# A change to a kernel

A Trainium2 kernel in raw Bass. Each change is traced through the code before it is run; then its result is given, and at the end why.

## The inputs

From the reference program:

~~~python
D_MODEL = 1024
BATCH = 1
SEQ = 256
DEPTH = 1
SC_WIDTH = D_MODEL // 4
SC_GROUPS = 4
SC_KERNEL = 3
SB_HEAD_DIM = 64
SB_HEADS = (D_MODEL // 4) // SB_HEAD_DIM
SB_WIDTH = SB_HEADS * SB_HEAD_DIM
SB_BLOCK = 128
SSM_INNER = D_MODEL // 2
SSM_HEAD_DIM = 64
SSM_HEADS = SSM_INNER // SSM_HEAD_DIM
SSM_GROUPS = 2
SSM_STATE = 64
SSM_CONV = 4
SSM_CHUNK = 256
SSM_CONV_DIM = SSM_INNER + 2 * SSM_GROUPS * SSM_STATE
N_BRANCH = 3
FFN_HIDDEN = -(-8 * D_MODEL // (3 * 256)) * 256
NORM_EPS = 1e-6
N_MOD = 6
PROJ_SIZES = (SC_WIDTH, SC_WIDTH, SC_WIDTH,
              SB_WIDTH, SB_WIDTH, SB_WIDTH,
              SSM_INNER, SSM_CONV_DIM, SSM_HEADS,
              D_MODEL, D_MODEL, D_MODEL)
IN_PROJ = sum(PROJ_SIZES)
MIX_WIDTH = D_MODEL
ATTN_WIDTH = MIX_WIDTH // 2
POOL_WIDTH = MIX_WIDTH - ATTN_WIDTH
N_HEADS = 8
HEAD_DIM = ATTN_WIDTH // N_HEADS
DILATED_BRANCHES = ((128, 1), (512, 4), (2048, 16))
MAX_SPAN = 2048
Q_BLOCK = 128
POOL_WINDOWS = (2, 4, 8, 16)
def setup_inputs(seed=0):
    out = dict(first_inputs(seed))
    for name, value in second_inputs(seed + 1).items():
        if name != "x":
            out[name + "_2"] = value
    return out
def setup_inputs(seed=0):
    import zlib
    import numpy as np
    out = dict(_drawn_inputs(seed))
    spreads = {}
    factors = {'ssm_conv_b': 8.0,
     'ssm_d': 6.394,
     'ssm_norm_w': 4.662,
     'b_ada_2': 5.412,
     'norm1_g_2': 5.341,
     'pool_scale_2': 3.599,
     'norm2_g_2': 3.697}
    for name, (base, spread) in spreads.items():
        noise = np.random.default_rng([zlib.crc32(name.encode()), seed]).standard_normal(out[name].shape)
        drawn = base * np.exp(spread * noise) if base else spread * noise
        out[name] = __import__('jax').numpy.asarray(drawn.astype(out[name].dtype))
    for name, factor in factors.items():
        out[name] = (out[name] * factor).astype(out[name].dtype)
    return out
~~~

## The kernel

This version passes the check below. Parts that the changes do not touch are left out, as marked.

~~~python
from contextlib import ExitStack
import numpy as np
import concourse.bass as bass
from concourse import mybir
ALU = mybir.AluOpType
ACT = mybir.ActivationFunctionType
F32 = mybir.dt.float32
F32R = mybir.dt.float32r
U32 = mybir.dt.uint32
X = mybir.AxisListType.X
P = 128
D = 1024
T = 256
NT = T // P
KC = D // P
UNIT = 2048
RING = 3
# ... lines 18 to 20 left out
TOPK = 16
# ... lines 22 to 30 left out
ORDER = [("xbc", j) for j in range(3)] + [("sc", j) for j in range(3)] + [("qk", 0), ("qk", 1), ("v", 0)]
# ... lines 32 to 39 left out
AT = {name: n for n, name in enumerate(ORDER)}
UNITS = len(ORDER)
# ... lines 42 to 51 stand in the diff
    if n < LATE_AT:
        return n - EARLY_ROWS
# ... lines 54 to 62 left out
    last = EXPERTS_EACH - FEW
# ... lines 64 to 76 left out
SMALL_N = _at
def build(nc, stream, mod_w, small, x, band, final_g, experts, out):
# ... lines 79 to 85 stand in the diff
        def rounded(name, host, at, *dims):
            t = nc.alloc_sbuf_tensor_at(name, [P, int(np.prod(dims))], F32R, offset=start[host] + 4 * at)
            return cut(t, 0, *dims)
        def cut(t, at, *dims):
            n = int(np.prod(dims))
            v = t[:, at:at + n]
            if len(dims) == 2:
                return v.rearrange("p (a b) -> p a b", a=dims[0])
            if len(dims) == 3:
                return v.rearrange("p (a b c) -> p a b c", a=dims[0], b=dims[1])
            return v
        ring = sb("ring", RING * UNIT)
        mod_ring = sb("mod_ring", 2 * UNIT)
        gate_area = sb("gate_area", 24 * T)
# ... lines 100 to 104 left out
        xn = sb("xn", NT * D)[:, :].rearrange("p (t d) -> p t d", t=NT)
        hT_flat = sb("hT", KC * T)
        hT = hT_flat[:, :].rearrange("p (k t) -> p k t", k=KC)
        mT_flat = sb("mT", KC * T)
        mT = mT_flat[:, :].rearrange("p (k t) -> p k t", k=KC)
        diag = sb("diag", D)
        gate_row = sb("gate_row", D)
        spare = sb("spare", UNIT)
# ... lines 113 to 115 left out
        cols = sb("cols", 64)
        stat = sb("stat", 64)
        dtb = sb("dtb", 192)
        ps = ctx.enter_context(nc.psum_tensor("ps", [P, 8, 512], F32))
        BM, BX = 2, 7
        B3 = 3
# ... lines 122 to 124 left out
        slot = [cut(ring, s * UNIT, UNIT) for s in range(RING)]
        gates = cut(gate_area, 0, 24, T)
# ... lines 127 to 147 left out
        sc = cut(areaA, 3090, 6, T)
        cx = cut(areaA, 4626, 2, T + 2)
        ya = cut(areaA, 5142, 2, T)
        qk = cut(areaA, 5654, 4, T)
        v1 = cut(areaA, 6678, NT, T)
        zg = cut(areaA, 7190, 4, T)
        sbl = cut(areaB, 0, 4, 384)
        sba = cut(areaB, 1536, 4, 384)
# ... lines 156 to 163 left out
        hid = cut(areaA, 512, 2, T)
        hid_h, hid_l = rounded("hid_h", "areaA", 1024, 2, T), rounded("hid_l", "areaA", 512, 2, T)
# ... lines 166 to 171 stand in the diff
        band_sb = cut(areaA, 4096, NT, 4, T)
        pooled = cut(areaA, 6144, 4, T)
# ... lines 174 to 200 left out
        w_in = [sem(f"w_in{s}") for s in range(RING)]
        unit_done = sem("unit_done")
# ... lines 203 to 207 left out
        evac = sem("evac")
        diag_ready, row_mm, row_ready = sem("diag_ready"), sem("row_mm"), sem("row_ready")
        dt_mm, dt_lin, dt_exp, dt_one, dt_log, a_exp, a_ready = (
            sem("dt_mm"), sem("dt_lin"), sem("dt_exp"), sem("dt_one"), sem("dt_log"), sem("a_exp"), sem("a_ready"))
        conv_done, xbc_ready = sem("conv_done"), sem("xbc_ready")
        sb_z, sb_log, sb_lk, sb_sum, sb_arg, sb_att, sb_out, sb_y = (
            sem("sb_z"), sem("sb_log"), sem("sb_lk"), sem("sb_sum"), sem("sb_arg"), sem("sb_att"), sem("sb_out"),
# ... lines 215 to 221 left out
        res_done = sem("res_done")
        silu_done, hid_ready, hid_step = sem("silu_done"), sem("hid_ready"), sem("hid_step")
# ... lines 224 to 229 stand in the diff
        at_read = sem("at_read")
        pool_mm, pool_ev, pool_out, pool_y = sem("pool_mm"), sem("pool_ev"), sem("pool_out"), sem("pool_y")
# ... lines 232 to 241 left out
        mod_early_in = [sem(f"mod_early_in{n}") for n in range(MOD_EARLY)]
        mod_summed, mod_used, mod_read = sem("mod_summed"), sem("mod_used"), sem("mod_read")
# ... lines 244 to 246 left out
        class Steps:
# ... lines 248 to 252 left out
            def wait(self, back=0):
                self.eng.wait_ge(self.s, self.n - back)
        block = ctx.enter_context(nc.Block())
        @block.sync
        def _(sp):
            n_c, n_late = SMALL["c2"][1], SMALL["pool_w"][0]
            sp.dma_start(sm[:, 0:n_c], small[:, 0:n_c]).then_inc(c_in, 16)
            def load_pair(j):
                for m in (2 * j, 2 * j + 1):
                    sp.dma_start(mod_place(m), mod_w[m]).then_inc(mod_arrived(m)[0], 16)
            def first_load(s):
                sp.dma_start(slot[s], stream[s]).then_inc(w_in[s], 16)
            load_pair(0)
            sp.dma_start(x_sb, x).then_inc(x_in, 16)
            sp.dma_start(sm[:, n_c:n_late], small[:, n_c:n_late]).then_inc(small_in, 16)
            load_pair(1)
            load_pair(2)
            first_load(0)
# ... lines 271 to 277 stand in the diff
                    sp.wait_ge(lo_pool, RING * i + (s - RING + 1 - SPLIT0))
                else:
                    sp.wait_ge(unit_done, RING * i + (s - RING + 1))
# ... lines 281 to 287 stand in the diff
                load(edge, s, RING * edge + s >= SPLIT0 + RING)
            with sp.Fori(edge + 1, edge2) as i:
                for s in range(RING):
# ... lines 291 to 295 left out
            sp.wait_ge(out_ready, 1)
            sp.dma_start(out[0:P, :], xn[:, 0, :]).then_inc(out_done, 16)
            for b in range(2):
                sp.wait_ge(out_ready, 2 + b)
                sp.dma_start(out[P:2 * P, 512 * b:512 * b + 512], xn[:, 1, 512 * b:512 * b + 512]).then_inc(out_done, 16)
            sp.wait_ge(out_done, 48)
        @block.tensor
        def _(pe):
# ... lines 304 to 310 stand in the diff
                    if m < MOD_EARLY and not columns:
                        at = 8 * (m % 2) + 2 * (m // 2) + b
                        o = ps[:, early_bank(m // 2), at:at + 1]
                    else:
                        o = columns[b] if columns else ps[:, BM, 2 * m + b:2 * m + b + 1]
                    at = T * sum_place(m) + b * P
# ... lines 317 to 319 left out
            def mod_units(*ms):
                for m in ms:
                    pe.wait_ge(mod_summed, m + 1)
                    if m in MOD_READS:
                        pe.wait_ge(mod_read, MOD_EARLY // 2 + MOD_READS.index(m))
                    elif m in (4, 6):
                        pe.wait_ge(mod_read, (1, 3)[m // 2 - 2])
                    mod_sum_over_partitions(m)
            def gemm_T(w, bank, rhs, new=None):
                for b in range(2):
                    for k in range(KC):
                        if new is not None and b == 0:
                            hT_chunk(new, k)
                        at = (b * KC + k) * P
                        last = mm(ps[:, bank, b * T:(b + 1) * T], w[:, at:at + P], rhs[:, k, :],
                                  start=(k == 0), stop=(k == KC - 1))
                return last
# ... lines 337 to 341 left out
            def mm3(o, lhs, rhs, start, stop, **kw):
                mm(o, lhs[1], rhs[0], start=start, stop=False, **kw)
                mm(o, lhs[0], rhs[1], start=False, stop=False, **kw)
                return mm(o, lhs[0], rhs[0], start=False, stop=stop, **kw)
            hT_parts = (hT_h, hT_l)
            def gemm3_T(w, bank, new=None):
                for b in range(2):
                    for k in range(KC):
                        if new is not None and b == 0:
                            hT_chunk(new, k)
                        at = (b * KC + k) * P
# ... lines 353 to 356 left out
            def bank_free():
                n = evacs[0]
                evacs[0] += 1
# ... lines 360 to 368 stand in the diff
                    for k in range(KC):
                        last = nc.tensor.transpose(ps[:, B3 + k // 2, (k % 2) * T + t * P:(k % 2) * T + (t + 1) * P],
                                                   xn[:, t, k * P:(k + 1) * P], c_("ident"))
# ... lines 372 to 392 left out
            def wide(kind, j, lhs, late_first=False):
                w = arrived(kind, j)
                bank = B3 + 2 * (j // 2)
                for t in range(NT):
                    for k in range(4):
                        kk = 4 * (j % 2) + k
                        last = mm(ps[:, bank + t, :], lhs[:, kk, t * P:(t + 1) * P], w[:, 512 * k:512 * k + 512],
                                  start=(kk == (4 if late_first else 0)), stop=(kk == (3 if late_first else KC - 1)),
                                  skip_group_check=late_first)
                last.then_inc(unit_done, 1)
# ... lines 403 to 406 left out
            def xbc_part(j, *ks):
                w = arrived("xbc", j)
                for b in range(2):
                    for k in ks:
                        pe.wait_ge(hT_act, k + 1)
                        at = (b * KC + k) * P
                        last = mm(ps[:, (0, 1, BX)[j], b * T:(b + 1) * T], w[:, at:at + P], hT[:, k, :],
                                  start=(k == 0 and b == 0), stop=(k == KC - 1), skip_group_check=True)
                if KC - 1 in ks:
                    last.then_inc(unit_done, 1)
# ... lines 417 to 423 left out
            mod_units(6, 7)
            xbc_part(2, 2, 3, 4, 5)
# ... lines 426 to 448 stand in the diff
                q, k = qk[r, h // 2, :], qk[r, 2 + h // 2, :]
                if part == 0:
# ... lines 451 to 456 stand in the diff
            last.then_inc(sb_z, 1)
            for j in range(2):
# ... lines 459 to 465 stand in the diff
                    for h in range(4):
                        sb_scores(h, 0, False)
                        mm(ps[:, B3 + h, P:T], c_("ones"), sbl[:, h, T:T + P], start=False, stop=False)
                        mm(ps[:, B3 + h, 0:T], c_("suffix"), sbl[:, h, 0:T], start=False, stop=True)
# ... lines 470 to 481 left out
                if j == 5:
                    pe.wait_ge(a_ready, 1)
                    pe.wait_ge(x_tok_ready, NT)
                    acs = ps[:, BX, 0:16]
# ... lines 486 to 491 stand in the diff
                    pe.wait_ge(evac, 9)
                    for h in range(4):
                        r = slice(64 * (h % 2), 64 * (h % 2) + 64)
                        o = ps[r, BX, (h // 2) * T:(h // 2) * T + T]
                        mm(o, v1[:, 0, 64 * h:64 * h + 64], sba[:, h, 0:T], start=True, stop=True)
                        last = mm(o[:, P:T], v1[:, 1, 64 * h:64 * h + 64], sba[:, h, T:T + P], start=False, stop=True,
                                  skip_group_check=True)
# ... lines 499 to 501 left out
                    for h in range(8):
                        o = ps[:, B3 + h // 2, (h % 2) * T:(h % 2) * T + T]
                        mm(o, a_rep[:, h, :], sm[:, lo:lo + T], start=True, stop=True)
# ... lines 505 to 511 stand in the diff
                        r = slice(64 * g, 64 * g + 64)
                        mm(ps[:, B3 + g, 0:T], xbc[r, 4, 0:P], xbc[r, 5, :], start=True, stop=True)
                        last = mm(ps[:, B3 + g, T:T + P], xbc[r, 4, P:T], xbc[r, 5, P:T], start=True, stop=True)
                    last.then_inc(bc_mm, 1)
                if j == 8:
                    pe.wait_ge(w_ready, 16)
                    for h in range(8):
# ... lines 519 to 522 left out
                        last = mm(o[:, P:T], x_tok[:, 1, 64 * h:64 * h + 64], decay[:, h, T:T + P], start=False, stop=True,
                                  skip_group_check=True)
# ... lines 525 to 536 left out
            for j in range(4):
                if j == 1:
                    pe.wait_ge(yms, 1)
                    pe.wait_ge(evac, 23)
# ... lines 541 to 544 left out
                at = 0
# ... lines 546 to 561 left out
            def down(w, first, final):
                for f in range(2):
                    for t in range(NT):
                        for n in range(2):
                            cols_f = slice(f * D + 512 * n, f * D + 512 * n + 512)
                            last = mm3(ps[:, B3 + 2 * n + t, :],
                                       [v[:, f, t * P:(t + 1) * P] for v in (hid_h, hid_l)],
                                       [v[:, cols_f] for v in w], first and f == 0, final and f == 1,
                                       skip_group_check=True)
# ... lines 571 to 771 left out
        def _(act):
# ... lines 773 to 786 left out
            def hT_part(n):
                for k in range(KC) if n == 0 else (0, 1, 4, 5):
                    act.wait_ge(x_T, KC // 2 * n + k // 2 + 1)
                    src = ps[:, B3 + k // 2, (k % 2) * T:(k % 2) * T + T]
# ... lines 791 to 796 stand in the diff
                act.wait_ge(col_ready, 15)
                for k in range(KC):
# ... lines 799 to 810 stand in the diff
            def half_copy(n, h, half):
                act.wait_ge(row_mm, 2 * n + h + 1)
                A(half, ps[:, BX, :], ACT.Identity).then_inc(row_ready, 1)
# ... lines 814 to 818 left out
            A(cols[:, 48:64], c_("c", 0, 16), ACT.Silu).then_inc(c_silu, 1)
            act.wait_ge(x_in, 16)
            squares(0, [x_sb[:, t, :] for t in range(NT)], [xn[:, t, :] for t in range(NT)])
            square_root(0, 2)
# ... lines 823 to 844 stand in the diff
            step.wait()
# ... lines 846 to 866 stand in the diff
                if j == 6:
# ... lines 868 to 878 left out
            act.wait_ge(unit_done, DONE("wo", 3))
# ... lines 880 to 886 left out
            for f in range(2):
                act.wait_ge(unit_done, DONE("gu", f))
                A(sg[:, f, :], ps[:, f, 0:T], ACT.Silu).then_inc(silu_done, 1)
                split_hi(SPLIT0 + 3 + f)
            with act.Fori(1, PAIRS) as i:
                for f in range(2):
                    act.wait_ge(unit_done, 3 * i + (AT["gu", 2 + f] - 3 + 1))
                    act.wait_ge(hid_ready, 2 * i + (f - 1))
                    A(sg[:, f, :], ps[:, f, 0:T], ACT.Silu).then_inc(silu_done, 1)
# ... lines 896 to 900 left out
            act.wait_ge(unit_done, DONE("dn", PAIRS - 1))
# ... lines 902 to 918 left out
            def att_exp(b):
                act.wait_ge(at_max, b + 1)
                for n in range(4):
                    for t, (lo, hi) in enumerate(((0, P), (P, 384))):
                        A(pnrm[:, n, lo:hi], pexp[:, n, lo:hi], ACT.Exp, scale=0.125,
                          bias=stat[:, 4 * t + n:4 * t + n + 1]).then_inc(at_exp, 1)
# ... lines 925 to 943 left out
            for g in range(4):
                A(mT[:, 4 + g, :], flat_ps[:, g * T:(g + 1) * T], ACT.Identity,
                  scale=c_("pool_scale", g, g + 1)).then_inc(act_step if g < 3 else pool_y, 1)
# ... lines 947 to 982 left out
            def gate_exp(n):
                act.wait_ge(top_v, n + 1)
                v = gate_h[0][:, n, :] if n < 2 else gate_h[(n - 1) % 2]
                A(v, v, ACT.Exp).then_inc(top_exp, 1)
# ... lines 987 to 996 left out
            for g in range(HEADS * GROUPS):
# ... lines 998 to 1004 left out
                if g == HEADS * GROUPS - 2:
                    act.wait_ge(res_done, NT * 3 + 1)
                    A(xn[:, 0, :], x_sb[:, 0, :], ACT.Square, accum_out=stat[:, 16:17]).then_inc(sq_sum, 1)
# ... lines 1008 to 1016 left out
        def _(pool):
            def load_mods(m0, m1):
                with pool.Fori(m0 // 2, m1 // 2) as i:
                    for n in range(2):
                        pool.wait_ge(mod_summed, 2 * i + (n - 1))
                        pool.sem_inc(pool_go, 1)
# ... lines 1023 to 1029 stand in the diff
                pool.dma_start(cut(mod_ring, (m % 2) * UNIT, UNIT),
                               mod_w[bass.ds(i * 2 + m, 1)].rearrange("o p n -> p (o n)")).then_inc(mod_in[m % 2], 16)
            def split_lo(u, i=0):
                s = u % RING
                pool.wait_ge(hi_ready, i * RING + (u - SPLIT0 + 1))
                nc.gpsimd.tensor_tensor(w_lo[s][:, HALF:], slot[s][:, HALF:], w_hi[s][:, HALF:].bitcast(F32),
                                        ALU.subtract).then_inc(lo_pool, 1)
            def hT_split(n):
                for m, k in enumerate((0, 1, 4, 5)):
# ... lines 1039 to 1044 stand in the diff
            split_lo(SPLIT0 + 2)
            split_lo(SPLIT0 + 3)
# ... lines 1047 to 1060 left out
            for n in range(EXPERTS_EACH):
# ... lines 1062 to 1066 left out
                if n == LATE_AT:
                    pool.wait_ge(unit_done, DONE("wq", HEADS - 1))
# ... lines 1069 to 1074 left out
        def _(dve):
# ... lines 1076 to 1096 left out
            def hT_part(n):
                dve.wait_ge(col_ready, (8, 10, 11, 15)[n])
                for k in (2, 3, 6, 7):
                    dve.wait_ge(x_T, KC // 2 * n + k // 2 + 1)
                    src = ps[:, B3 + k // 2, (k % 2) * T:(k % 2) * T + T]
                    scale, bias = (cols[:, c + k:c + k + 1] for c in (16 * n, 16 * n + 8))
# ... lines 1103 to 1129 left out
            def mod_units(m0, m1, between=None):
                for m in range(m0, m1, 2):
                    if m == 0:
                        dve.wait_ge(c_silu, 1)
                    elif m >= 4:
                        dve.wait_ge(mod_used, m - 2 if m < MOD_EARLY else max(MOD_EARLY, m - 6))
                    for n in range(2):
                        dve.wait_ge(*mod_arrived(m + n))
                    vec = cols[:, 48 + 8 * (m // 24):56 + 8 * (m // 24)]
                    for at, ins in enumerate(mod_products([mod_place(m), mod_place(m + 1)], sum_place(m), vec,
                                                          step.wait)):
                        step(ins)
                        if at == 7 and between:
                            between()
            def early_columns(j):
                dve.wait_ge(small_in, 16)
                dve.wait_ge(mod_used, 2 * j + 2)
                here, bias, summed = (v.rearrange("p (g c) -> p g c", g=2)[:, :, 2 * j:2 * j + 2]
                                      for v in (modT[:, 0:16], c_("mod_b", 0, 16), ps[:, early_bank(j), 0:16]))
                V.tensor_tensor(here, summed, bias, ALU.add).then_inc(mod_read, 1)
# ... lines 1150 to 1153 left out
                V.tensor_copy(cols[:, 8 + 2 * j:10 + 2 * j], modT[:, 2 * j:2 * j + 2]).then_inc(col_ready, 1)
            def modulation(m0, m1):
# ... lines 1156 to 1158 left out
                dve.wait_ge(mod_read, MOD_EARLY // 2 + MOD_READS.index(m1))
# ... lines 1160 to 1166 left out
            def residual(n, r, rows):
                dve.wait_ge(row_ready, rows)
                for t in range(NT):
# ... lines 1170 to 1177 left out
                    step.wait()
                    V.tensor_tensor(x_sb[:, t, :], x_sb[:, t, :], xn[:, t, :], ALU.add).then_inc(res_done, 1)
            step(V.memset(xbc_raw[:, :, 0:3], 0.0))
            step(V.memset(cx[:, :, 0:2], 0.0))
            mod_units(0, 2)
            normalise(0, rstd(0, 1))
# ... lines 1184 to 1191 stand in the diff
                            dve.wait_ge(evac, b // 2 + 1)
                        step(V.tensor_scalar(xbc[:, b, :], xbc_raw[:, b, 0:T], w, None, ALU.mult))
                    else:
                        step.wait(5)
                        ins = V.scalar_tensor_tensor(out=xbc[:, b, :], in0=xbc_raw[:, b, k:k + T], scalar=w,
                                                     in1=xbc[:, b, :], op0=ALU.mult, op1=ALU.add)
                        if k < 3:
# ... lines 1199 to 1217 stand in the diff
            step(V.scalar_tensor_tensor(out=dtb[:, 128:144], in0=u, scalar=-1.0, in1=e, op0=ALU.add,
                                        op1=ALU.subtract))
            step(V.reciprocal(dtb[:, 144:160], u))
            step.wait()
# ... lines 1222 to 1224 left out
            dve.wait_ge(dt_lin, 2)
            step(V.tensor_tensor(lin, lin, l, ALU.add))
            step.wait()
            step(V.tensor_tensor(dt, lin, dtb[:, 160:176], ALU.add))
            step.wait()
            dve.wait_ge(a_exp, 1)
            V.scalar_tensor_tensor(out=a.rearrange("p (t h) -> p t h", t=NT),
                                   in0=dt.rearrange("p (t h) -> p t h", t=NT), scalar=-1.0,
# ... lines 1233 to 1238 stand in the diff
            step.wait()
            for k in range(3):
                for b in range(2):
# ... lines 1242 to 1244 left out
                    else:
                        step.wait(1)
                        step(V.scalar_tensor_tensor(out=ya[:, b, :], in0=cx[:, b, k:k + T], scalar=w,
# ... lines 1248 to 1254 stand in the diff
                step(V.scalar_tensor_tensor(out=sbl[:, h, :], in0=ps[:, B3 + h, 0:384], scalar=0.0,
                                            in1=sbl[:, h, :], op0=ALU.max, op1=ALU.add))
            step.wait()
# ... lines 1258 to 1270 stand in the diff
            for h in range(8):
                col = ps[:, B3 + h // 2, (h % 2) * T:(h % 2) * T + T]
                V.scalar_tensor_tensor(out=decay[:, h, 0:T], in0=col, scalar=dtb[:, 176 + h:177 + h],
                                       in1=c_("ssm_bias", 0, T), op0=ALU.subtract, op1=ALU.add).then_inc(dec_arg, 1)
# ... lines 1275 to 1280 stand in the diff
                    dve.wait_ge(dec_exp, h // 4 + 1)
                for t, (lo, hi) in enumerate(((0, T), (T, 384))):
# ... lines 1283 to 1289 stand in the diff
                                            in1=ps[:, B3 + 2 + b // 2, (b % 2) * T:(b % 2) * T + T],
                                            op0=ALU.mult, op1=ALU.add))
            step.wait()
# ... lines 1293 to 1301 stand in the diff
            for b in range(4):
# ... lines 1303 to 1306 left out
            step.wait()
# ... lines 1308 to 1310 left out
            step.wait()
            spread(0, modT[:, 16:24])
# ... lines 1313 to 1319 stand in the diff
                    dve.wait_ge(evac, 23)
                banks = (3, 4, 5) if j % 2 == 0 else (6, 7, 0)
                pr = prod[3 * (j % 2):3 * (j % 2) + 3]
                for n in range(3):
                    step(V.tensor_tensor(pr[n], ps[:, banks[n], :].rearrange("p (b t) -> p b t", b=2),
                                         gates[:, 8 * n + 2 * j:8 * n + 2 * j + 2, :], ALU.mult))
                step.wait()
# ... lines 1327 to 1333 stand in the diff
            dve.wait_ge(res_done, 2)
            normalise(1, rstd(2, 1))
# ... lines 1336 to 1349 left out
            with dve.Fori(1, PAIRS) as i:
                split_lo(SPLIT0 + 5 - 3, i)
                dve.wait_ge(unit_done, 3 * i + (AT["dn", 0] - 3 + 1))
# ... lines 1353 to 1368 left out
            step.wait()
# ... lines 1370 to 1662 left out
    w_in = f["w_in"]
    at = np.cumsum([0, 768, 256, 256, 256, 512, 768, 8, 3072])
# ... lines 1665 to 1680 left out
    stream = np.stack([kinds[kind][j] for kind, j in ORDER])
# ... lines 1682 to 1715 left out
~~~

## The check

Each version is built for the chip and then run in the instruction-level simulator with its race detector on. The run must end, and the outputs must be finite and agree with the reference within bounds. A version can fail by a data race, a semaphore race, a deadlock, NaN or inf, wrong values, a read of memory that it has not written, or a refusal by the build. The simulator fills memory that was never written with NaN and refuses most reads of bytes that still belong to an earlier tile.

## Change 1, to the kernel above

~~~diff
--- before.py
+++ after.py
@@ -42,10 +42,15 @@
 SPLIT0 = AT["gu", 0]
 SPLITS = AT["wo2", 1] - SPLIT0
 HALF = 3 * UNIT // 4
+FIRST, EARLY_END = AT["sc", 0], AT["br", 0]
+MIDDLE = UNIT // 2
 MODS = 48
 MOD_EARLY = 8
 MOD_FRONT = 28
 MOD_READS = [8, 20, 48]
+POOL_LOADS = {7: 10, 9: 12, 10: 14, 13: 16, 14: 18, 16: 20, 18: 22, 22: 24}
+def ring_count(u):
+    return 16 * (u // RING + 1) if u < RING else 16 * (u // RING)
 def DONE(kind, j):
     return AT[kind, j] + 1
 def row_before(n):
@@ -79,7 +84,7 @@
     with ExitStack() as ctx:
         start = {}
         def sb(name, n, dt=F32):
-            start[name] = nc.sbuf_base
+            start[name] = -(-nc.sbuf_base // 32) * 32
             return ctx.enter_context(nc.sbuf_tensor(name, [P, n], dt))
         def sem(name):
             return ctx.enter_context(nc.semaphore(name))
@@ -166,6 +171,15 @@
         w_hi = [rounded(f"w_hi{s}", "gate_area", s * UNIT, UNIT) for s in range(RING)]
         w_lo = [rounded(f"w_lo{s}", "areaB", s * UNIT, UNIT) for s in range(RING)]
         hT_h, hT_l = rounded("hT_h", "mT", 0, KC, T), rounded("hT_l", "hT", 0, KC, T)
+        early_hi = [rounded("hi_spare", "spare", 0, UNIT), rounded("hi_xn", "xn", 0, UNIT),
+                    rounded("hi_diag", "diag", 0, UNIT)]
+        ring_lo = [rounded(f"ring_lo{s}", "ring", s * UNIT, UNIT) for s in range(RING)]
+        def early_slot(u):
+            return cut(gate_area, (u - FIRST) * UNIT, UNIT) if u < FIRST + RING else slot[u % RING]
+        def early_low(u):
+            return w_hi[u - FIRST] if u < FIRST + RING else ring_lo[u % RING]
+        def early_high(u):
+            return early_hi[u % RING]
         qk2 = cut(areaA, 0, 8, T)
         v2 = cut(areaA, 2048, NT, 512)
         u2 = cut(areaA, 3072, NT, 512)
@@ -224,6 +238,9 @@
         hi_ready = sem("hi_ready")
         lo_dve, lo_pool = sem("lo_dve"), sem("lo_pool")
         hTh_act, hT_lo = sem("hTh_act"), sem("hT_lo")
+        w_in_gate = [sem(f"w_in_gate{s}") for s in range(RING)]
+        early_hi_ready, early_lo_dve, early_lo_pool = sem("early_hi_ready"), sem("early_lo_dve"), sem("early_lo_pool")
+        hTh_first, hTl_dve, hTl_pool = sem("hTh_first"), sem("hTl_dve"), sem("hTl_pool")
         at_s, at_max, at_exp, at_p, at_T, at_pT, at_pv, at_o = (
             sem("at_s"), sem("at_max"), sem("at_exp"), sem("at_p"), sem("at_T"), sem("at_pT"), sem("at_pv"),
             sem("at_o"))
@@ -271,7 +288,13 @@
             first_load(1)
             load_pair(3)
             first_load(2)
+            for s in range(RING):
+                sp.wait_ge(mod_summed, 3 + s)
+                sp.dma_start(early_slot(FIRST + s), stream[FIRST + s]).then_inc(w_in_gate[s], 16)
             sp.dma_start(sm[:, n_late:], small[:, n_late:]).then_inc(late_in, 16)
+            for s in range(RING):
+                sp.wait_ge(unit_done, s + 1)
+                sp.dma_start(slot[s], stream[FIRST + RING + s]).then_inc(w_in[s], 16)
             def load(i, s, split):
                 if split:
                     sp.wait_ge(lo_dve, RING * i + (s - RING + 1 - SPLIT0))
@@ -281,7 +304,7 @@
                 sp.dma_start(slot[s], stream[bass.ds(RING * i + s, 1)].rearrange("o p n -> p (o n)"))\
                     .then_inc(w_in[s], 16)
             edge, edge2 = (SPLIT0 + RING) // RING, (SPLIT0 + SPLITS + RING) // RING
-            with sp.Fori(1, edge) as i:
+            with sp.Fori(3, edge) as i:
                 for s in range(RING):
                     load(i, s, False)
             for s in range(RING):
@@ -304,7 +327,7 @@
             mm = nc.tensor.matmul
             def arrived(kind, j):
                 u = AT[kind, j]
-                pe.wait_ge(w_in[u % RING], 16 * (u // RING + 1))
+                pe.wait_ge(w_in[u % RING], ring_count(u))
                 return slot[u % RING]
             def mod_sum_over_partitions(m, columns=None):
                 for b in range(2):
@@ -360,9 +383,40 @@
                 if n >= 2:
                     pe.wait_ge(evac, n - 1)
                 return n % 2
+            def early_half(u, b):
+                if b == 0:
+                    pe.wait_ge(early_lo_dve, u - FIRST + 1)
+                else:
+                    pe.wait_ge(early_lo_pool, u - FIRST + 1)
             def proj_T(kind, j):
-                w = arrived(kind, j)
-                gemm_T(w, bank_free(), hT).then_inc(unit_done, 1)
+                u, bank = AT[kind, j], bank_free()
+                w = early_high(u), early_low(u)
+                for b in range(2):
+                    early_half(u, b)
+                    for k in range(KC):
+                        at = (b * KC + k) * P
+                        last = mm3(ps[:, bank, b * T:(b + 1) * T], [v[:, at:at + P] for v in w],
+                                   [v[:, k, :] for v in hT_parts], k == 0, k == KC - 1)
+                last.then_inc(unit_done, 1)
+            def proj_first():
+                bank = bank_free()
+                w = early_high(FIRST), early_low(FIRST)
+                pe.wait_ge(hTh_first, KC)
+                for b in range(2):
+                    early_half(FIRST, b)
+                    for k in range(KC):
+                        at = (b * KC + k) * P
+                        for n in range(2):
+                            mm(ps[:, bank, b * T:(b + 1) * T], w[n][:, at:at + P], hT_h[:, k, :],
+                               start=(b == 0 and k == 0 and n == 0), stop=False, skip_group_check=True)
+                pe.wait_ge(hTl_dve, 4)
+                pe.wait_ge(hTl_pool, 4)
+                for b in range(2):
+                    for k in range(KC):
+                        at = (b * KC + k) * P
+                        last = mm(ps[:, bank, b * T:(b + 1) * T], w[0][:, at:at + P], hT_l[:, k, :],
+                                  start=False, stop=(k == KC - 1), skip_group_check=True)
+                last.then_inc(unit_done, 1)
             def transposes(n):
                 for t in range(NT):
                     pe.wait_ge(xn_ready, NT * n + t + 1)
@@ -426,23 +480,25 @@
             for j in range(3):
                 xbc_part(j, 6, 7)
             evacs[0] = 3
-            proj_T("sc", 0)
-            pe.wait_ge(evac, 3)
+            pe.wait_ge(hTh_first, 2)
             for t in range(NT):
                 for k in range(KC):
-                    last = mm(ps[:, BX, 8 * t:8 * t + 8], hT[:, k, t * P:(t + 1) * P],
+                    last = mm(ps[:, B3, 8 * t:8 * t + 8], hT[:, k, t * P:(t + 1) * P],
                               c_("w_dt", 8 * k, 8 * k + 8), start=(k == 0), stop=(k == KC - 1))
             last.then_inc(dt_mm, 1)
+            proj_first()
             for j in range(1, 3):
                 proj_T("sc", j)
             for j in range(2):
                 proj_T("qk", j)
-            w = arrived("v", 0)
             bank = bank_free()
+            w = early_high(AT["v", 0]), early_low(AT["v", 0])
             for t in range(NT):
                 for k in range(KC):
-                    last = mm(ps[:, bank, t * T:(t + 1) * T], hT[:, k, t * P:(t + 1) * P], w[:, k * T:(k + 1) * T],
-                              start=(k == 0), stop=(k == KC - 1))
+                    if t == 0 and k % 4 == 0:
+                        early_half(AT["v", 0], k // 4)
+                    last = mm3(ps[:, bank, t * T:(t + 1) * T], [v[:, k, t * P:(t + 1) * P] for v in hT_parts],
+                               [v[:, k * T:(k + 1) * T] for v in w], k == 0, k == KC - 1)
             last.then_inc(unit_done, 1)
             def sb_scores(h, part, stop):
                 r = slice(64 * (h % 2), 64 * (h % 2) + 64)
@@ -451,6 +507,7 @@
                     return mm(ps[:, B3 + h, 0:T], k[:, 0:P], q[:, :], start=True, stop=stop)
                 return mm(ps[:, B3 + h, T:T + P], k[:, P:T], q[:, P:T], start=True, stop=stop)
             pe.wait_ge(evac, 8)
+            pe.wait_ge(dt_lin, 1)
             for h in range(4):
                 sb_scores(h, 0, True)
                 last = sb_scores(h, 1, True)
@@ -459,7 +516,7 @@
                 proj_T("z", j)
             for j in range(12):
                 proj_T("gl", j)
-                if j == 3:
+                if j == 1:
                     mod_units(*range(8, 12))
                 if j == 2:
                     pe.wait_ge(sb_lk, 1)
@@ -486,6 +543,7 @@
                     mm(acs[:, 0:8], c_("tri"), dtb[:, 16:24], start=True, stop=True)
                     mm(acs[:, 8:16], c_("ones"), dtb[:, 16:24], start=True, stop=False)
                     mm(acs[:, 8:16], c_("tri"), dtb[:, 24:32], start=False, stop=True).then_inc(acs_col_mm, 1)
+                    mod_units(*range(12, 16))
                 if j == 6:
                     pe.wait_ge(acs_read, 1)
                     pe.wait_ge(sb_att, 1)
@@ -505,7 +563,6 @@
                         last = mm(o[:, P:T], a_rep[:, 8 + h, :], c_("tri"), start=False, stop=True,
                                   skip_group_check=True)
                     last.then_inc(acs_mm, 1)
-                    mod_units(*range(12, 16))
                 if j == 7:
                     pe.wait_ge(dec_arg, 16)
                     for g in range(2):
@@ -791,6 +848,10 @@
                     act.wait_ge(col_ready, 2 * (k // 2) + 2 if n == 0 else (8, 10, 11, 15)[n])
                     scale, bias = (cols[:, c + k:c + k + 1] for c in (16 * n, 16 * n + 8))
                     A(hT[:, k, :], src, ACT.Identity, scale=scale, bias=bias).then_inc(hT_act, 1)
+                    if n == 0 and k % 2:
+                        for m in (k - 1, k):
+                            A(hT_h[:, m, :], ps[:, B3 + k // 2, (m % 2) * T:(m % 2) * T + T], ACT.Identity,
+                              scale=cols[:, m:m + 1], bias=cols[:, 8 + m:9 + m]).then_inc(hTh_first, 1)
                     if n in (1, 2):
                         A(hT_h[:, k, :], src, ACT.Identity, scale=scale, bias=bias).then_inc(hTh_act, 1)
             def hT_tile(t):
@@ -799,12 +860,20 @@
                     act.wait_ge(x_T, KC // 2 * (3 + t) + 2 * (k // 4) + 2)
                     A(hT[:, k, t * P:(t + 1) * P], ps[:, B3 + t + 2 * (k // 4), (k % 4) * P:(k % 4 + 1) * P],
                       ACT.Identity, scale=cols[:, 48 + k:49 + k], bias=cols[:, 56 + k:57 + k]).then_inc(hT_act, 1)
+            def early_split(u):
+                if u < FIRST + RING:
+                    act.wait_ge(w_in_gate[u - FIRST], 16)
+                else:
+                    act.wait_ge(w_in[u % RING], ring_count(u))
+                    act.wait_ge(unit_done, u - RING + 1)
+                for half in (slice(0, MIDDLE), slice(MIDDLE, UNIT)):
+                    A(early_high(u)[:, half], early_slot(u)[:, half], ACT.Identity).then_inc(early_hi_ready, 1)
             def copy_out(kind, j, dst, func=ACT.Identity, scale=1.0, bank=0, w=512):
                 act.wait_ge(unit_done, DONE(kind, j))
                 src = ps[:, bank, :].rearrange("p (b t) -> p b t", b=2)
                 A(dst, src, func, scale=scale).then_inc(evac, 1)
             def split_hi(u, i=0):
-                act.wait_ge(w_in[u % RING], i * 16 + 16 * (u // RING + 1))
+                act.wait_ge(w_in[u % RING], i * 16 + ring_count(u))
                 if u >= SPLIT0 + RING:
                     act.wait_ge(unit_done, i * RING + (u - RING + 1))
                 A(w_hi[u % RING], slot[u % RING], ACT.Identity).then_inc(hi_ready, 1)
@@ -823,22 +892,37 @@
             act.wait_ge(small_in, 16)
             A(dtb[:, 32:40], c_("a_log"), ACT.Exp).then_inc(a_exp, 1)
             hT_part(0)
-            n = 0
-            for j in range(3):
+            def xbc_out(j):
                 copy_out("xbc", j, xbc_raw[:, 2 * j:2 * j + 2, 3:], bank=(0, 1, BX)[j])
-                n += 1
-            for j in range(3):
-                copy_out("sc", j, sc[:, 2 * j:2 * j + 2, :], bank=n % 2)
-                n += 1
+            def sc_out(j):
+                copy_out("sc", j, sc[:, 2 * j:2 * j + 2, :], bank=(AT["sc", j]) % 2)
+            def qk_out(j):
+                copy_out("qk", j, qk[:, 2 * j:2 * j + 2, :], scale=(0.125 if j == 0 else 1.0), bank=AT["qk", j] % 2)
+            def z_out(j):
+                copy_out("z", j, zg[:, 2 * j:2 * j + 2, :], func=ACT.Silu, bank=AT["z", j] % 2)
+            def gl_out(j):
+                copy_out("gl", j, gates[:, 2 * j:2 * j + 2, :], func=ACT.Sigmoid, bank=AT["gl", j] % 2)
+            early_split(3)
+            xbc_out(0)
+            early_split(4)
+            xbc_out(1)
+            xbc_out(2)
+            early_split(5)
+            sc_out(0)
+            early_split(6)
             act.wait_ge(dt_lin, 2)
             A(dtb[:, 64:80], dtb[:, 48:64], ACT.Exp, scale=-1.0).then_inc(dt_exp, 1)
+            sc_out(1)
+            early_split(7)
+            sc_out(2)
+            early_split(8)
             act.wait_ge(dt_one, 1)
             A(dtb[:, 96:112], dtb[:, 80:96], ACT.Ln).then_inc(dt_log, 1)
-            for j in range(2):
-                copy_out("qk", j, qk[:, 2 * j:2 * j + 2, :], scale=(0.125 if j == 0 else 1.0), bank=n % 2)
-                n += 1
-            copy_out("v", 0, v1, bank=n % 2)
-            n += 1
+            qk_out(0)
+            early_split(9)
+            qk_out(1)
+            early_split(10)
+            copy_out("v", 0, v1, bank=AT["v", 0] % 2)
             z4 = ps[:, B3:B3 + 4, 0:384]
             act.wait_ge(sb_z, 1)
             step(A(sbl, z4, ACT.Abs))
@@ -846,21 +930,24 @@
             step(A(sbl, sbl, ACT.Exp, scale=-1.0))
             step.wait()
             A(sbl, sbl, ACT.Ln, bias=1.0).then_inc(sb_log, 1)
+            early_split(11)
+            z_out(0)
             for b in range(6):
                 act.wait_ge(conv_done, b + 1)
                 A(xbc[:, b, :], xbc[:, b, :], ACT.Silu, bias=c_("ssm_b", b, b + 1)).then_inc(xbc_ready, 1)
-            for j in range(2):
-                copy_out("z", j, zg[:, 2 * j:2 * j + 2, :], func=ACT.Silu, bank=n % 2)
-                n += 1
+            z_out(1)
+            early_split(12)
             for j in range(12):
-                copy_out("gl", j, gates[:, 2 * j:2 * j + 2, :], func=ACT.Sigmoid, bank=n % 2)
-                n += 1
+                gl_out(j)
+                if AT["gl", j] + 2 < EARLY_END:
+                    early_split(AT["gl", j] + 2)
                 if j == 4:
-                    act.wait_ge(sb_arg, 1)
-                    A(sba, sba, ACT.Exp).then_inc(sb_att, 1)
                     for t in range(NT):
                         act.wait_ge(xs_T, t + 1)
                         A(x_tok[:, t, :], ps[:, BX, :], ACT.Identity).then_inc(x_tok_ready, 1)
+                if j == 3:
+                    act.wait_ge(sb_arg, 1)
+                    A(sba, sba, ACT.Exp).then_inc(sb_att, 1)
                 if j == 6:
                     act.wait_ge(sb_out, 1)
                     A(yb, ps[:, BX, :].rearrange("p (b t) -> p b t", b=2), ACT.Identity).then_inc(sb_y, 1)
@@ -1023,7 +1110,6 @@
                         pool.dma_start(cut(mod_ring, n * UNIT, UNIT),
                                        mod_w[bass.ds(2 * i + n, 1)].rearrange("o p n -> p (o n)"))\
                             .then_inc(mod_in[n], 16)
-            load_mods(MOD_EARLY, MOD_FRONT + 2)
             def load_mod(m, i=0):
                 pool.wait_ge(mod_summed, i * 2 + (m - 1))
                 pool.sem_inc(pool_go, 1)
@@ -1039,6 +1125,26 @@
                     pool.wait_ge(hTh_act, 4 * (n - 1) + m + 1)
                     nc.gpsimd.tensor_tensor(hT_l[:, k, :], hT[:, k, :], hT_h[:, k, :].bitcast(F32),
                                             ALU.subtract).then_inc(hT_lo, 1)
+            def early_lo(u):
+                pool.wait_ge(early_hi_ready, 2 * (u - FIRST) + 2)
+                nc.gpsimd.tensor_tensor(early_low(u)[:, MIDDLE:], early_slot(u)[:, MIDDLE:],
+                                        early_high(u)[:, MIDDLE:].bitcast(F32), ALU.subtract).then_inc(early_lo_pool, 1)
+            load_mod(8)
+            load_mod(9)
+            early_lo(3)
+            early_lo(4)
+            pool.wait_ge(dt_mm, 1)
+            pool.wait_ge(hTh_first, KC)
+            for k in (0, 1, 4, 5):
+                nc.gpsimd.tensor_tensor(hT_l[:, k, :], hT[:, k, :], hT_h[:, k, :].bitcast(F32), ALU.subtract)\
+                    .then_inc(hTl_pool, 1)
+            for u in range(5, EARLY_END):
+                early_lo(u)
+                if u in POOL_LOADS:
+                    load_mod(POOL_LOADS[u])
+                    load_mod(POOL_LOADS[u] + 1)
+            for m in range(26, MOD_FRONT + 2):
+                load_mod(m)
             split_lo(SPLIT0)
             split_lo(SPLIT0 + 1)
             hT_split(1)
@@ -1184,8 +1290,12 @@
             for m in range(1, MOD_EARLY // 2):
                 mod_units(2 * m, 2 * m + 2, lambda: early_columns(m - 1))
             early_columns(MOD_EARLY // 2 - 1)
-            for k in range(4):
-                for b in range(6):
+            def early_lo(unit):
+                dve.wait_ge(early_hi_ready, 2 * (unit - FIRST) + 1)
+                V.tensor_tensor(early_low(unit)[:, 0:MIDDLE], early_slot(unit)[:, 0:MIDDLE],
+                                early_high(unit)[:, 0:MIDDLE].bitcast(F32), ALU.subtract).then_inc(early_lo_dve, 1)
+            def conv_taps(k, blocks):
+                for b in blocks:
                     w = c_("ssm_w", 4 * b + k, 4 * b + k + 1)
                     if k == 0:
                         if b % 2 == 0:
@@ -1199,19 +1309,30 @@
                             step(ins)
                         else:
                             ins.then_inc(conv_done, 1)
-                if k == 2:
-                    step.wait()
             dt, a, ea = dtb[:, 0:16], dtb[:, 16:32], dtb[:, 32:40]
             mag, e, u, l, lin = dtb[:, 48:64], dtb[:, 64:80], dtb[:, 80:96], dtb[:, 96:112], dtb[:, 112:128]
+            conv_taps(0, (0, 1))
+            early_lo(3)
+            conv_taps(0, (2, 3, 4, 5))
+            early_lo(4)
             dve.wait_ge(dt_mm, 1)
+            dve.wait_ge(hTh_first, KC)
+            for k in (2, 3, 6, 7):
+                V.tensor_tensor(hT_l[:, k, :], hT[:, k, :], hT_h[:, k, :].bitcast(F32), ALU.subtract).then_inc(hTl_dve, 1)
             step(V.tensor_tensor(lin.rearrange("p (t h) -> p t h", t=NT),
-                                 ps[:, BX, 0:16].rearrange("p (t h) -> p t h", t=NT),
+                                 ps[:, B3, 0:16].rearrange("p (t h) -> p t h", t=NT),
                                  c_("dt_b").unsqueeze(1).to_broadcast([P, NT, 8]), ALU.add))
             step.wait()
             V.scalar_tensor_tensor(out=mag, in0=lin, scalar=-1.0, in1=lin, op0=ALU.mult, op1=ALU.max)\
                 .then_inc(dt_lin, 1)
             V.tensor_scalar(lin, lin, 0.0, None, ALU.max).then_inc(dt_lin, 1)
-            mod_units(8, 10)
+            conv_taps(1, range(6))
+            early_lo(5)
+            conv_taps(2, range(6))
+            step.wait()
+            conv_taps(3, range(6))
+            early_lo(6)
+            mod_units(8, 10, lambda: early_lo(7))
             dve.wait_ge(dt_exp, 1)
             V.tensor_scalar(u, e, 1.0, None, ALU.add).then_inc(dt_one, 1)
             dve.wait_ge(dt_one, 1)
@@ -1233,6 +1354,7 @@
                                    in1=ea.unsqueeze(1).to_broadcast([P, NT, 8]), op0=ALU.mult, op1=ALU.mult)\
                 .then_inc(a_ready, 1)
             dve.wait_ge(a_ready, 1)
+            early_lo(8)
             V.tensor_copy(a_rep, a.unsqueeze(2).to_broadcast([P, 16, P])).then_inc(a_ready, 1)
             dve.wait_ge(evac, 6)
             step(V.tensor_tensor(cx[:, :, 2:], sc[:, 2:4, :], sc[:, 4:6, :], ALU.mult))
@@ -1248,7 +1370,9 @@
                                                     in1=ya[:, b, :], op0=ALU.mult, op1=ALU.add))
             step.wait()
             V.tensor_tensor(ya, ya, sc[:, 0:2, :], ALU.mult).then_inc(ya_ready, 1)
-            mod_units(10, 12)
+            mod_units(10, 12, lambda: early_lo(9))
+            early_lo(10)
+            mod_units(12, 14)
             z4 = ps[:, B3:B3 + 4, 0:384]
             dve.wait_ge(sb_log, 1)
             for h in range(4):
@@ -1258,13 +1382,20 @@
             dve.wait_ge(late_in, 16)
             V.tensor_tensor(sbl, sbl, c_("sb_keep").unsqueeze(1).to_broadcast([P, 4, 384]), ALU.mult)\
                 .then_inc(sb_lk, 1)
-            mod_units(12, 16)
+            early_lo(11)
+            early_lo(12)
+            mod_units(14, 16, lambda: early_lo(13))
+            mod_units(16, 18, lambda: early_lo(14))
             dve.wait_ge(sb_sum, 1)
             V.tensor_tensor(sba, z4, c_("sb_bias").unsqueeze(1).to_broadcast([P, 4, 384]), ALU.add)\
                 .then_inc(sb_arg, 1)
-            mod_units(16, 20)
+            early_lo(15)
+            mod_units(18, 20)
+            early_lo(16)
+            early_lo(17)
             dve.wait_ge(acs_col_mm, 1)
             V.tensor_copy(dtb[:, 176:192], ps[:, BX, 0:16]).then_inc(acs_read, 1)
+            early_lo(18)
             mod_units(20, 22)
             dve.wait_ge(acs_mm, 1)
             dve.wait_ge(acs_read, 1)
@@ -1275,6 +1406,7 @@
                 V.scalar_tensor_tensor(out=decay[:, h, T:384], in0=col[:, P:T], scalar=dtb[:, 184 + h:185 + h],
                                        in1=c_("ssm_bias", T, 384), op0=ALU.subtract, op1=ALU.add)\
                     .then_inc(dec_arg, 1)
+            early_lo(19)
             dve.wait_ge(bc_mm, 1)
             for h in range(8):
                 if h % 4 == 0:
@@ -1283,7 +1415,7 @@
                     V.scalar_tensor_tensor(out=decay[:, h, lo:hi], in0=decay[:, h, lo:hi],
                                            scalar=dt[:, 8 * t + h:8 * t + h + 1], in1=ps[:, B3 + h // 4, lo:hi],
                                            op0=ALU.mult, op1=ALU.mult).then_inc(w_ready, 1)
-            mod_units(22, 24)
+            early_lo(20)
             dve.wait_ge(y_mm, 1)
             for b in range(4):
                 step(V.scalar_tensor_tensor(out=yc[:, b, :], in0=xbc[:, b, :], scalar=c_("ssm_d", b, b + 1),
@@ -1293,9 +1425,11 @@
             step(V.tensor_tensor(yc, yc, zg, ALU.mult))
             step.wait()
             V.tensor_tensor(ysq, yc, yc, ALU.mult).then_inc(ysq_ready, 1)
+            early_lo(21)
             dve.wait_ge(ysum_mm, 1)
             V.tensor_scalar(ysq[:, 0:2, :], ps[:, BX, :].rearrange("p (b t) -> p b t", b=2), 1.0 / (2 * P), EPS, ALU.mult,
                             ALU.add).then_inc(yms, 1)
+            early_lo(22)
             dve.wait_ge(yroot, 1)
             step(V.reciprocal(ysq[:, 0:2, :], ysq[:, 0:2, :]))
             step.wait()
@@ -1313,7 +1447,7 @@
             step(V.scalar_tensor_tensor(out=cols[:, 16:24], in0=modT[:, 32:40], scalar=1.0, in1=c_("g_pre_ffn"),
                                         op0=ALU.add, op1=ALU.mult))
             V.tensor_copy(cols[:, 24:32], modT[:, 24:32]).then_inc(col_ready, 2)
-            mod_units(24, 26)
+            mod_units(22, 24)
             for j in range(4):
                 dve.wait_ge(unit_done, DONE("br", j))
                 if j == 0:
@@ -1327,7 +1461,7 @@
                 step(V.tensor_tensor(pr[0], pr[0], pr[1], ALU.add))
                 step.wait()
                 V.tensor_tensor(mT[:, 2 * j:2 * j + 2, :], pr[0], pr[2], ALU.add).then_inc(merged, 1)
-            mod_units(26, MOD_FRONT)
+            mod_units(24, MOD_FRONT)
             split_lo(SPLIT0)
             split_lo(SPLIT0 + 1)
             residual(0, rstd(1, 2), 2)
~~~

### Trace

1. Inventory in diff order.
 - Constants: `FIRST`=3 (`sc`,0). ORDER gives qk 6-7 and v 8; z 9-10 and gl 11-22 follow, so `EARLY_END`=23, matching the printed `wait_ge(evac, 23)`.
 - `ring_count`, `POOL_LOADS`: counts for `w_in` and the order of the mod loads.
 - `start[name]` rounded up to 32 bytes.
 - New F32R views on spare, xn, diag (running into gate_row) and ring; `w_hi` reused on gate_area. Ten new semaphore names.
 - SP: units 3-5 go to gate_area, 6-8 to the ring, and the loop starts at 3.
 - PE: three-product `proj_T`, `proj_first`, v; dt moves from bank 7 to bank 3; `mod_units` calls move.
 - ACT: `hT_h` copies, `early_split`, reordered evacuations.
 - Pool: loads interleaved with `early_lo`.
 - DVE: `early_lo`, `conv_taps`, `mod_units` regrouped.

2. Are the views in bounds? diag has 1024 words and is followed directly by gate_row with 1024, so `hi_diag` covers 2048 words exactly. spare and xn hold 2048 each. Each of these is a multiple of 32 bytes, so rounding the start leaves no gap. `hT_l` lies on hT and `hT_h` on mT, as before.

3. Ring counts. `w_in[0]` gets 16 for unit 0, 32 for unit 6 and 48 for unit 9. `ring_count(6)`=32, `ring_count(9)`=48, `ring_count(0)`=16. Units 3-5 use `w_in_gate` and wait for 16. `split_hi` adds 16*i to the same count. The count is one load lower everywhere from unit 6 on, as needed.

4. Slot reuse. Units 6, 7, 8 wait for `unit_done` 1, 2, 3, so xbc has read the slot. In `Fori(3, edge)`, i=3, s=0 loads unit 9 after `unit_done` 7. Unit 6's low part overwrites its own slot in place and is last read by unit 6, so the load is ordered. A middle case: unit 16 waits for 14, which means unit 13 is finished.

5. High buffer reuse. `early_split(6)` waits for `unit_done` 4, so unit 3 is finished with spare. `early_split(22)` waits for 20, so unit 19 is finished. PE passed both `early_half` waits for the old unit, so the subtract readers are done too. First writes to spare, xn and diag come after `hT_part(0)`, which needs `x_T` 4 (the transposes of xn are over) and `col_ready` 8, hence all eight early mods used.

6. Does `spread(0, ...)` hit diag while unit 20 reads it? Before it, DVE runs `early_lo(22)`, waiting for `early_hi_ready` 39. ACT posts that after `gl_out(9)`, which needs `unit_done` 21. Unit 20 is then complete. gate_row shares this bound.

7. hT in place. `hT_l` overwrites hT, which xbc and dt read. DVE and Pool both wait for `dt_mm` 1 and `hTh_first` 8. ACT raises `hTh_first` twice on each of four odd k, 8 in all. dt follows every `xbc_part`, and matmuls complete in program order. The two engines take k 2,3,6,7 and 0,1,4,5, so all eight chunks are covered; PE waits for 4 and 4. Afterwards z and gl use `hT_parts`, never plain hT.

8. Bank 3 for dt. It held transposes k=0,1. `pe.wait_ge(hTh_first, 2)` comes after both ACT reads of each. DVE reads `ps[:, B3, 0:16]` after `dt_mm`; `sb_scores` overwrites only after `dt_lin` 1, raised after the step wait on that read. Banks 4-6 are free, since PE waited for `hTh_first` 8.

9. `proj_first` accumulation. The only start is at b=0, k=0, n=0. By the Trainium skill's PSUM page it clears the bits of the whole bank, so columns of b=1 overwrite first and then add. The three products are high*h, low*h, high*l. `mm3` in `proj_T` starts b=1 afresh once b=0 is complete, and that keeps b=0's data. Bank: evacs 3 gives bank 1 after evac 2. ACT's `AT["sc", j] % 2` is also 1. From there n equals the unit number (v 8, z 9, gl 11), so parities agree.

10. v halves. Columns k*T with k=0..3 end at 1024 = `MIDDLE`, and the second wait comes at k=4. In `proj_T`, b=1 starts at 8*128=1024.

11. Convolution. `step.wait(5)` with six blocks per tap covers the same block of the preceding tap. The extra `lin` step only pushes the old tap further back, which the wait still covers. Between taps 2 and 3 there is a full `step.wait()`.

12. Deadlock, first part. Pool loads 8, 9 at `mod_summed` 7, 8, before any split dependence. DVE's `mod_units(8,10)` contains `early_lo(7)`: ACT's `early_split(7)` needs units up to 4, whose low halves are already made. Load 11 needs `mod_summed` 10, which does not depend on Pool again. Loads 12, 13 need 12, given by `mod_units(10,12)`, whose `early_lo(9)` follows `qk_out(0)`. Loads 14, 15 need 14, from `mod_units(12,14)`.

13. Deadlock, middle. `early_lo(12)` needs `z_out(1)`, so units 9, 10 on both engines; both were issued earlier. `mod_units(16,18)` needs `mod_used` 10: PE supplies 8-11 after gl 1 (unit 12), already split. `mod_units(20,22)` needs 14, supplied by the moved `mod_units(12..15)` at gl 5 (unit 16). `sb_arg` is waited on after `gl_out(3)`; unit 14 was split before DVE waited for `sb_sum`. DVE made 16 and 17 before waiting for `acs_col_mm`.

14. Deadlock, end. `early_lo(19)` precedes `bc_mm`, and 20 precedes `y_mm`; gl 7 and gl 8 are units 18, 19. `early_lo(22)` comes after `ysum_mm`. Would PE issue `ysum_mm` only after gl 11? That line is left out, as are the calls for mods 16 on. After gl 9 or gl 10 it closes, because 21 is already split. `mod_units(22,24)` moved later needs `mod_used` 16, which is met. PE's unit 20 in `MOD_READS` waits for the modulation read, so it lies beyond spread's inputs and cannot precede them. Loads 24, 25 need 24, given before DVE's br wait; 26-29 match the old range.

15. Other owners. mT is newly live from the first norm to gl 11, and its first printed later writer is `merged`, after br 0. Whether a left-out view (`a_rep`, product scratch, `mod_place`) uses mT or spare is not printed. gate_area loads wait for `mod_summed` 3, 4, 5. `gates` is written from `gl_out(0)`, long after units 3-5.

16. Weighing. Every printed write has a wait to close it, and the dependence chain runs to the end. The riskiest new access is the in-place `hT_l` over hT, closed by `wait_ge(dt_mm, 1)` with `hTh_first`; next is diag, closed by `early_hi_ready` 39. What remains uncertain is hidden aliases and the place of `ysum_mm`. The forecast is that the version passes.

Verdict before the run: it passes the check (chance of passing: 70 in 100).

### Result

The version passed the check. It also gave the right result on a Trainium2 chip.

## Why change 1 passed

A near version deadlocked:

~~~text
DeadlockException: Deadlock detected!
simulate(): machine quiescent with 41 timeline(s) still parked — deadlock:
  core 0 I-3802: parked on SemWait { wait: SyncWait { sync_type: semaphore, id: 109, ant_name: Some("unit_done"), wait_mode: sem_ge_imm, wait_value: Some(15), wait_reg: None }, receive_overhead_ns: 8 }
  core 0 I-4499: parked on SemWait { wait: SyncWait { sync_type: semaphore, id: 232, ant_name: Some("mod_summed"), wait_mode: sem_ge_imm, wait_value: Some(17), wait_reg: None }, receive_overhead_ns: 8 }
[cut]
~~~

From that version to this one:

~~~diff
--- before.py
+++ after.py
@@ -517,5 +517,5 @@
             for j in range(12):
                 proj_T("gl", j)
-                if j == 3:
+                if j == 1:
                     mod_units(*range(8, 12))
                 if j == 2:
~~~

The tightest chain is the mod work on DVE against the split units on PE. DVE makes the first low half of unit 14 only inside `mod_units(16, 18, lambda: early_lo(14))`, and that call first waits for `mod_used` 16 - 6 = 10. PE needs this half for gl 3 through `pe.wait_ge(early_lo_dve, u - FIRST + 1)`, a wait for 12.

With `if j == 1:` PE sums mods 8 to 11 after gl 1, unit 12. DVE's low half of unit 12, and mods 8 to 11 in `mod_summed`, come earlier in DVE's program; Pool makes the other half, and the loads before it in Pool's program wait for no more than `mod_summed` 14. So `mod_used` reaches 10 before unit 14 is needed.

With `if j == 3:` PE sums them after gl 3. PE then waits for DVE's half of unit 14 while DVE waits for PE's `mod_used`. The message fits: I-3802, waiting for `unit_done` 15, is likely ACT's `gl_out(3)`; I-4499, waiting for `mod_summed` 17, is likely Pool's `load_mod(18)`, which stands after its own `early_lo(14)`. The PE and DVE waits of the cycle are not among the printed lines of the message. The deciding rule, each engine's waits in program order against the other's increments, comes from the code.

The trace in hindsight. Step 13 decided it: "PE supplies 8-11 after gl 1 (unit 12), already split". It names the wait for `mod_used` 10, but does not say that unit 14's half lies inside that call, which is what closes the cycle in the near version.

Step 1, "Ten new semaphore names", is false: seven names are printed, one of them a list of three, so nine semaphores.

Step 12, "Loads 12, 13 need 12", is false for load 12, which waits for 11. Likewise load 14 waits for 13, and in step 14 load 24 waits for 23.

Steps 14 and 15 rested on left-out lines: the place of `ysum_mm`, the later mod calls and hidden aliases. The simulator pass settles those for the check; the reported chip run gave the right result.

To carry over. When work that one engine needs is put inside another engine's call as a callback, list the waits that this call makes before the callback, check that the increments which the needing engine itself makes for them come earlier in its program than its wait for that work, and follow the other increments through the engines that make them.
